# A change to a kernel

A Trainium2 kernel in raw Bass. Each change is traced through the code before it is run; then its result is given, and at the end why.

## The inputs

From the reference program:

~~~python
D_MODEL = 1024
BATCH = 1
SEQ = 256
DEPTH = 1
MIX_WIDTH = D_MODEL
POOL_WIDTH = MIX_WIDTH // 2
POOL_WINDOWS = (2, 4, 8, 16)
N_POOL_GROUPS = len(POOL_WINDOWS)
POOL_GROUP_DIM = POOL_WIDTH // N_POOL_GROUPS
ATTN_WIDTH = MIX_WIDTH - POOL_WIDTH
HEAD_DIM = 64
N_ATTN_HEADS = ATTN_WIDTH // HEAD_DIM
DILATED_BRANCHES = ((128, 1), (512, 4), (2048, 16))
ATTN_BLOCK = 128
IN_WIDTH = POOL_WIDTH + 3 * ATTN_WIDTH
N_REL_BUCKETS = 32
REL_MAX_EXACT = N_REL_BUCKETS // 2
REL_MAX_DISTANCE = 2048
N_EXPERTS = 32
TOP_K = 4
D_EXPERT = D_MODEL
SWIGLU_LIMIT = 7.0
SWIGLU_ALPHA = 1.702
MOE_BLOCK = 128
PLE_DIM = 256
NORM_EPS = 1e-6
NEG_INF = -1e30
DEPTH_2 = 2
EPS = 1e-6
ROPE_THETA = 10000.0
NEG_INF_2 = -1e30
D_FF = 2816
N_BRANCH = 3
MIX_WIDTH_2 = 512
MLA_HEADS = 8
MLA_Q_RANK = 256
MLA_KV_RANK = 128
MLA_NOPE = 64
MLA_ROPE = 32
MLA_V = 64
MLA_QK = MLA_NOPE + MLA_ROPE
ATTN_BLOCK_Q = 128
GDN_HEADS = 4
GDN_DK = 128
GDN_DV = 128
GDN_CONV = 4
GDN_CHUNK = 64
MOBA_HEADS = 8
def setup_inputs(seed=0):
    out = dict(first_inputs(seed))
    for name, value in second_inputs(seed + 1).items():
        if name != "x":
            out[name + "_2"] = value
    return out
def setup_inputs(seed=0):
    import zlib
    import numpy as np
    out = dict(_drawn_inputs(seed))
    spreads = {}
    factors = {'b_gate_up': 8.0,
     'b_down': 8.0,
     'g_ple': 5.631,
     'ffa_norm_2': 4.241,
     'mix_norm_2': 3.331,
     'mla_cq_norm_2': 8.0,
     'mla_ckv_norm_2': 8.0,
     'mla_q_norm_2': 8.0,
     'mla_k_norm_2': 8.0,
     'gdn_out_norm_2': 7.176,
     'moba_q_norm_2': 8.0,
     'moba_k_norm_2': 8.0,
     'ffb_norm_2': 5.158}
    for name, (base, spread) in spreads.items():
        noise = np.random.default_rng([zlib.crc32(name.encode()), seed]).standard_normal(out[name].shape)
        drawn = base * np.exp(spread * noise) if base else spread * noise
        out[name] = jnp.asarray(drawn.astype(out[name].dtype))
    for name, factor in factors.items():
        out[name] = (out[name] * factor).astype(out[name].dtype)
    return out
~~~

## The kernel

This version passes the check below. Parts that the changes do not touch are left out, as marked.

~~~python
import concourse.bass as bass
from concourse import mybir
from concourse.alu_op_type import AluOpType as ALU
from contextlib import ExitStack, contextmanager
from itertools import chain
import numpy as np
F32 = mybir.dt.float32
I32 = mybir.dt.int32
F32R = mybir.dt.float32r
ACT = mybir.ActivationFunctionType
AX = mybir.AxisListType
P = 128
S, D = 256, 1024
NT, KC = S // P, D // P
EPS = 1e-6
NEG = -1e30
H, V = 8, 64
E, TOPK, FE = 32, 4, 1024
# ... lines 19 to 25 stand in the diff
FFN_STEPS = [("in", 0), ("in", 1), ("in", 2)]
for _i in range(4):
    FFN_STEPS += [("in", 2 * _i + 3), ("out", _i), ("in", 2 * _i + 4)]
FFN_STEPS += [("out", 4), ("out", 5)]
MLA_COLS = 424
MIX_HALVES = [("mla", 0), ("mla", 1), ("gdn", 1, 0), ("gdn", 1, 1), ("gdn", 0, 0), ("up", 0), ("up", 1),
# ... lines 32 to 47 left out
LAYERS = 2
# ... lines 49 to 51 left out
    at, out = 0, {}
# ... lines 53 to 63 left out
SILU_TMP, STATS, SCRATCH = 2048, 18804, 19172
RAW_SLOTS, SPLIT_SLOTS = 4, 3
LAYER_COUNT = {
# ... lines 67 to 73 left out
class BankUses:
    def __init__(self, start=(0,) * 8):
        self.count, self.at = list(start), {}
    def add(self, key, bank):
        self.at[key] = (bank, self.count[bank])
        self.count[bank] += 1
class Core:
    def __init__(self, nc, ctx):
        self.nc, self.ctx, self.names = nc, ctx, {}
        sb = lambda name, shape, dt=F32: ctx.enter_context(nc.sbuf_tensor(name, shape, dt))
        self.x = sb("x_res", [P, NT, D])
        self.h = sb("h_rows", [P, NT, D])
        self.const = sb("const", [P, CONST["all"][1]])
        self.fvec = sb("fvec", [P, FVEC["all"][1]])
        self.lvec = sb("lvec", [P, LVEC["all"][1]])
# ... lines 89 to 105 stand in the diff
        self.raw = [sb(f"raw{i}", [P, HALF // 2]) for i in range(RAW_SLOTS)]
        self.w = [[sb(f"w_{part}{i}", [P, HALF], F32R) for i in range(SPLIT_SLOTS)] for part in ("hi", "lo")]
        self.hT2 = [sb(f"hT_{part}", [P, KC, S], F32R) for part in ("hi", "lo")]
        self.act2 = [sb(f"act_{part}", [P, 12, S], F32R) for part in ("hi", "lo")]
    def c(self, name, w=None):
        a, b = CONST[name]
        return self.const[:, a:b]
# ... lines 113 to 118 left out
    def s(self, at, *shape):
        n = int(np.prod(shape))
        v = self.scratch[:, at:at + n]
        if len(shape) == 1:
            return v
        names = "abcd"[:len(shape)]
        return v.rearrange(f"p ({' '.join(names)}) -> p {' '.join(names)}", **dict(zip(names, shape)))
# ... lines 126 to 129 left out
        self.part, self.uses = part, self.parts[part]
    @contextmanager
    def inside(self, part):
        here = self.part
        self.enter(part)
        yield
        self.enter(here)
# ... lines 137 to 142 left out
    def sem(self, name):
        return self.named("layer" if self.part in range(LAYERS) else self.part, name)
    def at(self, name, n):
        before = self.part * LAYER_COUNT[name] if self.part in range(LAYERS) else 0
        return self.sem(name), n + before if before else n
# ... lines 148 to 160 left out
    def borrow(self, eng, key):
        b, k = self.uses.at[key]
        if k:
            eng.wait_ge(self.bank_free[b], k)
        return self.bank[b], self.bank_full[b], self.bank_free[b]
    def filled(self, eng, key):
        b, k = self.uses.at[key]
        eng.wait_ge(self.bank_full[b], k + 1)
        return self.bank[b], self.bank_free[b]
    def evacuated(self, eng, *keys):
        for key in keys:
            b, k = self.uses.at[key]
            eng.wait_ge(self.bank_free[b], k + 1)
def part(bank, *shape):
    n = int(np.prod(shape))
    names = "abc"[:len(shape)]
    return bank[:, 0:n].rearrange(f"p ({' '.join(names)}) -> p {' '.join(names)}", **dict(zip(names, shape)))
def chain_of(eng, sem, count):
    def link(ins):
        count[0] += 1
        ins.then_inc(sem, 1)
        eng.wait_ge(sem, count[0])
# ... lines 183 to 190 left out
def bc(ap, shape):
    return ap.to_broadcast(shape)
def norm_uses(uses, n, banks=(0, 1, 2, 3)):
    for t in range(NT):
        for half in range(2):
# ... lines 196 to 203 left out
def norm_dve(k, dve, link, n, gain, power=0):
# ... lines 205 to 209 left out
    for half in range(2):
        for t in range(NT):
            b, free = k.filled(dve, ("norm", n, t, half))
            nc.vector.tensor_tensor(k.hT[:, 4 * half:4 * half + 4, t * P:(t + 1) * P], part(b, 4, P),
                                    bc(gain[:, 4 * half:4 * half + 4].unsqueeze(2), [P, 4, P]), ALU.mult).then_inc(free, 1)
def norm_pe(k, pe, n):
    nc = k.nc
    for half in range(2):
# ... lines 218 to 223 left out
                last = nc.tensor.transpose(b[:, j * P:(j + 1) * P], k.h[:, t, c * P:(c + 1) * P], k.c("ident"))
            last.then_inc(full, 1)
def hT_written(k, eng, n, halves=(0, 1)):
# ... lines 227 to 235 left out
    for half in range(2):
# ... lines 237 to 260 left out
                    last = nc.tensor.transpose(b[0:d, j * P:(j + 1) * P], a.qk[:, row, :], k.c("ident"))
# ... lines 262 to 284 left out
                    last = nc.tensor.transpose(b[:, at:at + P], a.prob[t][:, h, c * P:(c + 1) * P], k.c("ident"))
            last.then_inc(full, 1)
    for t in range(NT):
        b, full = k.claim(pe, ("oT", n, t))
# ... lines 289 to 317 left out
        b, free = k.filled(dve, ("score", n, t, pair))
# ... lines 319 to 339 left out
        b, free = k.filled(dve, ("oT", n, t))
# ... lines 341 to 348 left out
        b, full = k.claim(pe, key + (t,))
# ... lines 350 to 356 left out
class Splits:
    def __init__(self, k, eng):
        self.k, self.eng, self.done = k, eng, 0
    def to(self, end):
# ... lines 361 to 367 left out
    if half[0] in ("ffn0", "ffn1"):
# ... lines 369 to 389 left out
    layer, at = divmod(i, len(HALVES))
# ... lines 391 to 399 left out
def hi_act(k, act, i):
    if i >= SPLIT_SLOTS:
        act.wait_ge(*half_read(k, i - SPLIT_SLOTS))
    for n, at in pieces(i):
        act.wait_ge(k.later_arrived[n % RAW_SLOTS], 16 * (n // RAW_SLOTS + 1))
        k.nc.scalar.copy(k.w[0][i % SPLIT_SLOTS][:, at], k.raw[n % RAW_SLOTS][:, 0:at.stop - at.start]).then_inc(k.shared("weights_hi"), 1)
def lo_pool(k, pool, i):
    for n, at in pieces(i):
# ... lines 408 to 422 left out
        b, full = k.claim(pe, key)
# ... lines 424 to 435 left out
    for h, half in enumerate(halves):
        w = weights_pe(k, pe, half, 512)
        for t, (b, full) in enumerate(banks):
# ... lines 439 to 448 left out
        for half in range(2):
# ... lines 450 to 453 left out
    st, at = k.s(STATS, 8), columns_half(half)
# ... lines 455 to 460 left out
def lnorm_hi(k, act, n, t, half):
    b, _free = k.filled(act, ("norm", n, t, half))
    k.nc.scalar.copy(k.hT2[0][:, 4 * half:4 * half + 4, t * P:(t + 1) * P], part(b, 4, P)).then_inc(k.sem("hT_hi"), 1)
def lnorm_variance(k, dve, link, n, t):
    V_, st = k.nc.vector, k.s(STATS, 8)
# ... lines 466 to 468 left out
    link(V_.scalar_tensor_tensor(out=first, in0=second, scalar=1.0 / D, in1=first, op0=ALU.mult, op1=ALU.add))
    V_.reciprocal(first, first).then_inc(k.sem("variance_inverse"), 1)
def lnorm_h(k, dve, n, t, half):
    v, at = k.s(STATS, 8)[:, 2 * t:2 * t + 1], columns_half(half)
# ... lines 473 to 478 left out
    b, free = k.filled(dve, ("norm", n, t, half))
# ... lines 480 to 483 left out
    for half in range(2):
        pe.wait_ge(*k.at("h_ready", 4 * n + 2 * t + half + 1))
        b, full = k.claim(pe, ("norm", n, t, half))
        for j in range(4):
            c = 4 * half + j
            last = k.nc.tensor.transpose(b[:, j * P:(j + 1) * P], k.h[:, t, c * P:(c + 1) * P], k.c("ident"))
# ... lines 490 to 517 left out
def lnorm_dve(k, dve, link, n, evacuate, last_first=False):
# ... lines 519 to 538 left out
    for t, half in lo_order(n)[done:]:
# ... lines 540 to 554 left out
        for g, (b, full) in enumerate(banks):
# ... lines 556 to 565 left out
def ffn_out_pe(k, pe, n, u, out):
    nc = k.nc
    pe.wait_ge(*k.at("act_lo", FFN_IN_UNITS * n + min(2 * u + 2, FFN_IN_UNITS)))
    def product(w, c, i, t, v):
        return mm3(nc, out[t, v][0][:, :], [a[:, c % 12, t * P:(t + 1) * P] for a in k.act2],
                   [a[:, i, v * 512:(v + 1) * 512] for a in w], start=(c == 0), stop=(c == FC - 1))
# ... lines 572 to 603 left out
        b, free = k.filled(act, ("gate", n, u))
        k.nc.scalar.activation(silu[:, u % 2, :], b[:, :], ACT.Silu).then_inc(free, 1)
        k.evacuated(act, ("up", n, u))
        at = 2 * u % 12
# ... lines 608 to 615 left out
        b, free = k.filled(dve, ("up", n, u))
# ... lines 617 to 624 left out
    b, free = k.filled(dve, ("ffn_out", n, t, v))
# ... lines 626 to 633 left out
        at = (A_QK, D_QK)[n]
# ... lines 635 to 643 left out
        self.half = (16, 32)[n]
        self.rope_at = (64, 0)[n]
        self.groups = ([(0, 2 * NT)], [(0, NT), (NT, 2 * NT)])[n]
# ... lines 647 to 651 left out
    V_ = k.nc.vector
# ... lines 653 to 661 left out
    V_, (r0, r1) = k.nc.vector, a.groups[g]
# ... lines 663 to 668 left out
    V_, (r0, r1) = k.nc.vector, a.groups[g]
# ... lines 670 to 673 left out
    b, full, _free = k.borrow(dve, ("rope", a.n, 0))
# ... lines 675 to 678 left out
def rope_dve(k, dve, link, a, g):
    V_, (r0, r1) = k.nc.vector, a.groups[g]
# ... lines 681 to 684 left out
    rows = a.qk.rearrange("p (r h) d -> p r h d", h=H)[:, r0:r1]
    x1, x2 = rows[:, :, :, a.rope_at:a.rope_at + a.half], rows[:, :, :, a.rope_at + a.half:a.rope_at + 2 * a.half]
    c1, s2, c2, s1 = (bc(table[:, j, r0:r1].unsqueeze(2), [P, r1 - r0, H, a.half]) for j in range(4))
    first = V_.tensor_tensor(tmp[0], x1, s1, ALU.mult)
# ... lines 689 to 693 left out
    last = V_.tensor_tensor(x2, x2, c2, ALU.mult)
# ... lines 695 to 710 left out
def moba_act(k, act, a, i):
    for t in range(NT):
        b, free = k.filled(act, ("moba", i, t))
        to = a.v[:, t] if i == 2 else a.qk[:, (i * NT + t) * H:(i * NT + t + 1) * H, :]
        k.nc.scalar.copy(to, part(b, H, 64)).then_inc(free, 1)
# ... lines 716 to 726 left out
        for half in range(2):
# ... lines 728 to 730 left out
                last = k.nc.tensor.transpose(b[0:a.d, j * P:(j + 1) * P], a.qk[:, row, :], k.c("ident"))
            last.then_inc(full, 1)
def transposed_act(k, act, a):
    act.wait_ge(*k.at("q_scale", 1))
    for q, t in QKT:
        for half in range(2):
            b, free = k.filled(act, ("qkT", a.n, q, t, half))
            to = a.qkT[0:a.d, q, 4 * half:4 * half + 4, t * P:(t + 1) * P]
            if a.n == 0 and q == 0:
                k.nc.scalar.activation(to, part(b, 4, P)[0:a.d], ACT.Identity, scale=k.s(T_SMALL, 1)[0:a.d]).then_inc(free, 1)
            else:
                k.nc.scalar.copy(to, part(b, 4, P)[0:a.d]).then_inc(free, 1)
# ... lines 743 to 759 left out
    V_, w, per = k.nc.vector, (t + 1) * P, (4, 2)[t]
    b, free = k.filled(dve, ("score", a.n, t, g))
    s = a.prob[t][:, per * g:per * g + per, :]
    mask = bc(k.c("causal")[:, (1 - t) * P:2 * P].unsqueeze(1), [P, per, w])
    V_.scalar_tensor_tensor(out=s, in0=part(b, per, w), scalar=a.d ** -0.5, in1=mask, op0=ALU.mult, op1=ALU.add).then_inc(free, 1)
# ... lines 765 to 774 left out
    V_, w, per = k.nc.vector, (t + 1) * P, (4, 2)[t]
# ... lines 776 to 793 left out
        b, full = k.claim(pe, ("pT", a.n, t, g))
# ... lines 795 to 799 left out
                last = k.nc.tensor.transpose(b[:, at:at + P], a.prob[t][:, h, c * P:(c + 1) * P], k.c("ident"))
# ... lines 801 to 804 left out
        b, free = k.filled(act, ("pT", a.n, t, g))
# ... lines 806 to 809 left out
        b, full = k.claim(pe, ("oT", a.n, t))
# ... lines 811 to 819 left out
        b, free = k.filled(dve, ("oT", a.n, t))
# ... lines 821 to 823 left out
class Gdn:
    def __init__(self, k):
# ... lines 826 to 830 left out
        self.P = k.s(A_QK + 2048, NT, GH, P)
# ... lines 832 to 839 left out
        small = lambda at, *shape: k.s(STATS + 208 + at, *shape)
# ... lines 841 to 849 left out
        last = nc.tensor.matmul(b[:, h * P:(h + 1) * P], lhsT[:, h, :], rhs[:, h, :], start=True, stop=True)
# ... lines 851 to 858 left out
        last = k.nc.scalar.activation(G.cv[:, c, :], b[:, j * S:(j + 1) * S], ACT.Identity, scale=conv[:, c, 3:4])
# ... lines 860 to 863 left out
    b, free = k.filled(dve, ("raw", i, pair))
# ... lines 865 to 881 left out
def gate_logits_act(k, act):
# ... lines 883 to 886 left out
    nc.scalar.activation(G.beta, G.b_in, ACT.Tanh, scale=0.5)
    act.wait_ge(*k.at("ex_ready", 1))
    nc.scalar.activation(G.ln, G.ex, ACT.Ln, bias=1.0).then_inc(k.sem("softplus"), 1)
def gate_logits_dve(k, dve, link):
    G, V_ = Gdn(k), k.nc.vector
# ... lines 892 to 894 left out
    link(V_.scalar_tensor_tensor(out=G.xa, in0=G.xa, scalar=0.0, in1=G.ln, op0=ALU.max, op1=ALU.add))
    V_.tensor_tensor(G.g, G.xa, bc(G.eal.unsqueeze(1), [P, NT, GH]), ALU.mult).then_inc(k.sem("g_ready"), 1)
# ... lines 897 to 906 left out
    b, full = k.claim(pe, ("gc",))
# ... lines 908 to 913 left out
        b, full = k.claim(pe, ("gcB", t))
        nc.tensor.matmul(b[:, :], k.c("ones"), G.gdiag[:, t, :, :], start=True, stop=True).then_inc(full, 1)
def decay_dve(k, dve):
    G, V_ = Gdn(k), k.nc.vector
    b, free = k.filled(dve, ("gc",))
# ... lines 919 to 922 left out
        b, free = k.filled(dve, ("gcB", t))
# ... lines 924 to 942 left out
    b, full = k.claim(pe, ("ss",))
# ... lines 944 to 950 left out
    G, V_ = Gdn(k), k.nc.vector
    b, free = k.filled(dve, ("ss",))
# ... lines 953 to 958 left out
        ins = V_.tensor_tensor(G.bdiag[:, t], same(k, "ident"), heads(G.beta2[:, t, :]), ALU.mult)
# ... lines 960 to 969 left out
        b, full = k.claim(pe, (name, t))
# ... lines 971 to 977 left out
        b, full = k.claim(pe, ("betaB", t))
# ... lines 979 to 983 left out
        b, full = k.claim(pe, key)
        for h in range(GH):
            last = nc.tensor.transpose(b[:, h * P:(h + 1) * P], G.cv[:, c0 + h, t * P:(t + 1) * P], k.c("ident"))
        last.then_inc(full, 1)
def turned_act(k, act):
    G, nc = Gdn(k), k.nc
    for t in range(NT):
        b, free = k.filled(act, ("vT", t))
        nc.scalar.copy(G.v[:, t], part(b, GH, P)).then_inc(free, 1)
# ... lines 993 to 995 left out
    b, free = k.filled(dve, ("kdec",))
    k.nc.vector.tensor_tensor(G.kdec, part(b, GH, P), heads(G.dk), ALU.mult).then_inc(free, 1)
def inner_dve(k, dve, link):
    G, V_ = Gdn(k), k.nc.vector
    dve.wait_ge(*k.at("decay_ready", 2))
    for t in range(NT):
        b, free = k.filled(dve, ("KK", t))
        V_.tensor_tensor(G.m[:, t], part(b, GH, P), G.decay[:, t], ALU.mult).then_inc(free, 1)
    for t in range(NT):
        b, free = k.filled(dve, ("QK", t))
        V_.tensor_tensor(G.qk[:, t], part(b, GH, P), G.decay[:, t], ALU.mult).then_inc(free, 1)
def lower_dve(k, dve, link):
    G, V_ = Gdn(k), k.nc.vector
    for t in range(NT):
        b, free = k.filled(dve, ("betaB", t))
# ... lines 1011 to 1017 left out
    for t in range(NT):
        V_.tensor_tensor(G.XT[:, t], same(k, "ident"), G.XT[:, t], ALU.subtract).then_inc(k.sem("xt_ready"), 1)
# ... lines 1020 to 1022 left out
        b, full = k.claim(pe, ("X", t))
        pe.wait_ge(*k.at("xt_ready", t + 1))
        for h in range(GH):
            last = nc.tensor.transpose(b[:, h * P:(h + 1) * P], G.XT[:, t, h, :], k.c("ident"))
        last.then_inc(full, 1)
def first_level_act(k, act):
    G = Gdn(k)
    for t in range(NT):
        b, free = k.filled(act, ("X", t))
        k.nc.scalar.copy(G.X[:, t], part(b, GH, P)).then_inc(free, 1)
# ... lines 1033 to 1035 left out
        b, full = k.claim(pe, ("P", lev, t))
# ... lines 1037 to 1045 left out
        b, full = k.claim(pe, ("PX", lev, t))
        heads_mm(nc, b, G.P[:, t], G.XT[:, t]).then_inc(full, 1)
def level_dve(k, dve, lev):
    G, V_ = Gdn(k), k.nc.vector
    mask = bc(k.c("levels")[:, lev * P:(lev + 1) * P].unsqueeze(1), [P, GH, P])
    for t in range(NT):
        b, free = k.filled(dve, ("P", lev, t))
# ... lines 1053 to 1059 left out
        b, free = k.filled(dve, ("PX", lev, t))
# ... lines 1061 to 1066 left out
    b, full = k.claim(pe, ("vn", 0))
# ... lines 1068 to 1072 left out
    b, full = k.claim(pe, ("S1",))
    heads_mm(nc, b, G.kdec, G.vn[:, 0]).then_inc(full, 1)
    b, full = k.claim(pe, ("go", 0))
# ... lines 1076 to 1078 left out
    b, full = k.claim(pe, ("KS",))
    heads_mm(nc, b, G.cv[:, GH:2 * GH, P:2 * P], G.S1).then_inc(full, 1)
    b, full = k.claim(pe, ("QS",))
    heads_mm(nc, b, G.cv[:, 0:GH, P:2 * P], G.S1).then_inc(full, 1)
    fill(2)
    b, full = k.claim(pe, ("vn", 1))
# ... lines 1085 to 1089 left out
    b, full = k.claim(pe, ("go", 1))
# ... lines 1091 to 1094 left out
    G, V_ = Gdn(k), k.nc.vector
# ... lines 1096 to 1101 left out
    G, V_ = Gdn(k), k.nc.vector
    b, free = k.filled(dve, ("vn", 0))
    V_.tensor_copy(G.vn[:, 0], part(b, GH, P)).then_inc(free, 1)
    b, free = k.filled(dve, ("S1",))
# ... lines 1106 to 1122 left out
def z_gain_dve(k, dve):
    k.evacuated(dve, ("z", 0), ("z", 1))
    z8 = k.h[:, 0, :].rearrange("p (a n) -> p a n", n=P)
    k.nc.vector.tensor_tensor(z8, z8, bc(k.lv("out_norm").unsqueeze(1), [P, 8, P]), ALU.mult).then_inc(k.sem("z_ready"), 1)
# ... lines 1127 to 1152 left out
def out_turned_act(k, act, t):
    b, _free = k.filled(act, ("goT", t))
    k.nc.scalar.copy(k.act2[0][:, 4:8, t * P:(t + 1) * P], part(b, 4, P)).then_inc(k.sem("go_hi"), 1)
# ... lines 1156 to 1163 left out
def gates_act(k, act, splits, n, q):
    b, free = k.filled(act, ("gates", n, q))
    k.nc.scalar.activation(k.s(GATE_AT[n] + 512 * q, 512), b[:, :], ACT.Tanh, scale=0.5).then_inc(free, 1)
# ... lines 1167 to 1170 left out
def branch_dve(k, dve, link, n, dp):
# ... lines 1172 to 1175 left out
    to = g if n == 0 else b[:, :]
    gated = V_.scalar_tensor_tensor(out=to, in0=g, scalar=1.0, in1=b[:, :], op0=ALU.add, op1=ALU.mult)
# ... lines 1178 to 1198 left out
def wout_pe(k, pe):
    nc = k.nc
    banks = {(t, v): k.claim(pe, ("wout", t, v)) for t in range(NT) for v in range(2)}
    def product(w, h, t, v):
        for c in range(4):
            last = mm3(nc, banks[t, v][0][:, :], [a[:, 4 * h + c, t * P:(t + 1) * P] for a in k.hT2], [a[:, c, :] for a in w],
                       start=(h == 0 and c == 0), stop=(h == 1 and c == 3))
        return last
# ... lines 1207 to 1214 left out
    for t in range(NT):
        for v in range(2):
            product(w[v], 1, t, v).then_inc(banks[t, v][1], 1)
# ... lines 1218 to 1244 left out
def first_part(k, dram, block):
    nc, uses = k.nc, k.parts["first"]
    k.enter("first")
    bias = k.h[:, :, :].rearrange("p t (a n) -> p (t a) n", n=2 * P)
# ... lines 1249 to 1254 left out
    def _(sp):
# ... lines 1256 to 1262 left out
        for u in range(2):
            sp.dma_start(k.ring[u][:, :], dram["first_units"][u]).then_inc(k.arrived[u], 16)
        sp.dma_start(k.scratch[:, F_POOLMAT:F_POOLMAT + POOL_WORDS], dram["poolmat"]).then_inc(k.sem("pool_in"), 16)
        sp.dma_start(w_pool, dram["w_pool"].rearrange("o g c d -> c (o g) d")).then_inc(k.sem("pool_in"), 16)
        for u in range(2, FIRST_UNITS):
            sp.dma_start(k.ring[u][:, :], dram["first_units"][u]).then_inc(k.arrived[u], 16)
# ... lines 1269 to 1273 left out
        for h in range(H):
            src = bass.AP(base.tensor, base.offset + h * DIST, [[1, P], [1, 2 * P]])
            sp.dma_start(bias[:, h, :], src).then_inc(k.sem("bias_loaded"), 16)
        for u in range(EXPERT_UNITS):
            if u == 4:
# ... lines 1279 to 1284 stand in the diff
    @block.tensor
    def _(pe):
        pe.wait_ge(*k.at("const_loaded", 16))
        norm_pe(k, pe, 0)
        b, full = k.claim(pe, ("dist",))
# ... lines 1290 to 1292 left out
        for i in range(4):
            pe.wait_ge(k.arrived[i], 16)
# ... lines 1295 to 1307 left out
        for i in range(4):
            b, full = k.claim(pe, ("flip", i))
            nc.tensor.matmul(b[:, :], k.c("flip"), bias[:, 2 * i:2 * i + 2, :], start=True, stop=True).then_inc(full, 1)
# ... lines 1311 to 1313 left out
        def wout(t, v, chunks):
            if t == 0:
                pe.wait_ge(k.arrived[4 + v], 16)
# ... lines 1317 to 1335 left out
    def _(act):
        norm_act(k, act, 0, (k.sem("x_loaded"), 16))
        for i in range(4):
            for t in range(NT):
                b, free = k.filled(act, ("rows", i, t))
                to = (a.qk[:, t * H:(t + 1) * H, :], a.qk[:, (NT + t) * H:(NT + t + 1) * H, :], a.v[:, t, :, :],
                      u_rows[:, t])[i]
                nc.scalar.copy(to, part(b, *((4, P) if i == 3 else (H, 64)))).then_inc(free, 1)
# ... lines 1344 to 1346 left out
    def _(dve):
# ... lines 1348 to 1362 left out
        for i in range(4):
            b, free = k.filled(dve, ("flip", i))
            nc.vector.tensor_copy(bias[:, 2 * i:2 * i + 2, :], part(b, 2, 2 * P)).then_inc(free, 1)
        k.evacuated(dve, *[("flip", i) for i in range(4)])
        attn_dve(k, dve, link, a, FIRST_D ** -0.5,
                 lambda t, pair: bias[:, 2 * pair:2 * pair + 2, (1 - t) * P:2 * P])
SL = 64
ROUNDS = S // SL
M_XSEL, M_ACT, M_ROWS, M_GU, M_SIG, M_Y = 0, 512, 1024, 2048, 3072, 3584
M_SEL, M_GSEL, M_GSELT, M_ZERO, M_RANK, M_GATE = 4096, 4352, 4608, 4864, 4992, 5250
# ... lines 1373 to 1378 stand in the diff
    for r in range(ROUNDS):
        sp.dma_start(bgu[:, r * E:(r + 1) * E, :], dram["b_gu"]).then_inc(k.sem("b_loaded"), 16)
    sp.dma_start(b_down[0:E, :], dram["b_down"].rearrange("o e d -> (o e) d")).then_inc(k.sem("b_loaded"), 16)
def router_turned_pe(k, pe, t, half):
    b, full = k.claim(pe, ("norm", 0, t, half))
    with k.inside("first"):
        k.evacuated(pe, ("wout", t, half))
    for j in range(4):
        c = 4 * half + j
        last = k.nc.tensor.transpose(b[:, j * P:(j + 1) * P], k.x[:, t, c * P:(c + 1) * P], k.c("ident"))
# ... lines 1389 to 1415 left out
def experts_part(k, dram, block):
# ... lines 1417 to 1419 left out
    full_of = {key: k.sem(f"turn_full_{name}") for key, name in name_of.items()}
    free_of = {key: k.sem(f"turn_free_{name}") for key, name in name_of.items()}
    def turn_claim(pe, key, it):
        pe.wait_ge(free_of[TURN_BEFORE[key]], it + 1)
        return k.bank[TURN_KEYS[key]], full_of[key]
    def turn_filled(eng, key, it):
        eng.wait_ge(full_of[key], it + (2 if key[0] == "gather" else 1))
        return k.bank[TURN_KEYS[key]], free_of[key]
    def turn_evacuated(eng, key, it):
        eng.wait_ge(free_of[key], it + 1)
    xsel, acts, rows, gu = k.s(M_XSEL, KC, SL), k.s(M_ACT, KC, SL), k.s(M_ROWS, 2, 512), k.s(M_GU, 2, 4, P)
    sig, y, sel, gsel, gselT = k.s(M_SIG, 2, 4, SL), k.s(M_Y, 512), k.s(M_SEL, NT, P), k.s(M_GSEL, NT, P), k.s(M_GSELT, NT, P)
    rank, gate, bgu = k.s(M_RANK, NT, TURNS), k.s(M_GATE, NT, TURNS), k.s(M_BGU, ROUNDS * E, 16)
    b_down = k.s(M_BDOWN, D)
    small = lambda at, *shape: k.s(M_ROUTE + at, *shape)
    logits, chosen, ex, raw = (small(64 * i, NT, E) for i in range(4))
# ... lines 1436 to 1461 stand in the diff
    def _(pe):
        k.enter("moe")
        for t in range(NT):
            for v in range(2):
# ... lines 1466 to 1468 left out
                nc.tensor.matmul(b[:, :], y[0:E, 0:P], y[0:E, :], start=True, stop=False)
# ... lines 1470 to 1483 left out
        def gather(banks, first=0):
            for half, (b, full) in enumerate(banks, first):
                for j in range(4):
                    c = 4 * half + j
                    for t in range(NT):
                        last = nc.tensor.matmul(b[:, j * P:(j + 1) * P], k.h[:, t, c * P:(c + 1) * P], sel[:, t, :],
                                                start=(t == 0), stop=(t == 1))
                last.then_inc(full, 1)
        pe.wait_ge(*k.at("sel_ready", 1))
        k.evacuated(pe, ("count",), ("logits", 0))
        gather([(k.bank[0], full_of["gather", 0])])
        b, full = k.claim(pe, ("gateT",))
        pe.wait_ge(*k.at("gate_ready", 1))
        for t in range(NT):
            last = nc.tensor.transpose(b[0:E, t * P:(t + 1) * P], gate[:, t, 0:E], k.c("ident"))
# ... lines 1499 to 1508 stand in the diff
                                            start=start and c == 0, stop=stop and c == 3)
            return last
        def scatter(last=False):
            for t in range(NT):
                for v in range(2):
                    half, b = slice(v * SL, (v + 1) * SL), 4 + 2 * t + v
                    ins = nc.tensor.matmul(k.bank[b][:, :], gselT[half, t, :], y[half, :], start=False, stop=last)
                    if last:
                        ins.then_inc(k.bank_full[b], 1)
        def transposed(half, it):
            b, full = turn_claim(pe, ("gu", half), it)
            turn_evacuated(pe, ("rows", half), it)
# ... lines 1521 to 1553 stand in the diff
        for t in range(NT):
            for v in range(2):
                nc.tensor.matmul(k.bank[4 + 2 * t + v][:, :], gateT[0:E, t, :], b_down[0:E, v * 512:(v + 1) * 512], start=False, stop=False)
        for key in (("selT",), ("y",)):
            turn_evacuated(pe, key, turns)
        scatter(last=True)
        with k.inside("ple"):
            ple_first_pe(k, pe)
    @block.scalar
    def _(act):
        k.enter("moe")
        nc.scalar.activation(st[:, 6:7], k.c("ones")[:, 0:1], ACT.Sqrt)
        for t in range(NT):
            for half in range(2):
                with k.inside("first"):
                    k.evacuated(act, ("wout", t, half))
                nc.scalar.activation(k.h[:, t, columns_half(half)], k.x[:, t, columns_half(half)], ACT.Square,
                                     accum_out=st[:, 2 * t + half:2 * t + half + 1]).then_inc(k.sem("ss_ready"), 1)
            act.wait_ge(*k.at("variance_inverse", t + 1))
            nc.scalar.activation(st[:, 2 * t:2 * t + 1], st[:, 2 * t:2 * t + 1], ACT.Sqrt).then_inc(k.sem("norm_rstd"), 1)
        nc.scalar.activation(st[:, 6:7], k.c("ones")[:, 0:1], ACT.Exp)
        act.wait_ge(*k.at("centred", 1))
# ... lines 1576 to 1593 stand in the diff
        link = chain_of(dve, k.dve_step, k.linked)
        gain = k.f("g_ffn")
        k.enter("moe")
        def x_sum(t, v):
            with k.inside("first"):
# ... lines 1599 to 1601 left out
        def hT_of(t, half):
            b, free = k.filled(dve, ("norm", 0, t, half))
            V_.tensor_tensor(k.hT[:, 4 * half:4 * half + 4, t * P:(t + 1) * P], part(b, 4, P),
                             bc(gain[:, 4 * half:4 * half + 4].unsqueeze(2), [P, 4, P]), ALU.mult).then_inc(free, 1)
# ... lines 1606 to 1630 left out
        V_.memset(gselT, 0.0).then_inc(free_of["selT",], 1)
# ... lines 1632 to 1656 left out
        def select(out, col, gated, done):
            for t in range(NT):
                g = gate[:, t, col] if gated else None
                ins = V_.tensor_scalar(out[:, t, :], k.c("slot"), rank[:, t, col], g, ALU.is_equal,
                                       *((ALU.mult,) if gated else ()))
            ins.then_inc(k.sem(done), 1)
# ... lines 1663 to 1667 left out
        for r in range(ROUNDS):
            ins = V_.tensor_tensor(gate[:, :, r * E:(r + 1) * E], ex, wide(den), ALU.mult)
        ins.then_inc(k.sem("gate_ready"), 1)
        b, free = k.filled(dve, ("count",))
        V_.tensor_reduce(count, b[:, 0:E], AX.X, ALU.max).then_inc(free, 1)
        k.evacuated(dve, ("count",))
        for r in range(1, ROUNDS):
# ... lines 1675 to 1681 stand in the diff
                             bc(gain[:, 4 * half:4 * half + 4].unsqueeze(2), [P, 4, SL]), ALU.mult).then_inc(free, 1)
        for half in range(2):
# ... lines 1684 to 1714 stand in the diff
    uses = BankUses(start)
    for t in range(NT):
        for v in range(2):
            uses.add(("proj", v, t), 2 * t + v)
    norm_uses(uses, 0, (4, 5, 6, 7))
# ... lines 1720 to 1723 left out
def ple_weights_sync(k, sp, dram):
    for v in range(2):
        sp.dma_start(k.s(PLE_W[v], UNIT), dram["ple_units"][v]).then_inc(k.sem(f"ple_arrived{v}"), 16)
def ple_proj_sync(k, sp, dram):
    words = PLE_WORDS[2]
    sp.dma_start(k.ring[0][:, 0:words], dram["ple_units"][2, :, 0:words]).then_inc(k.sem("proj_arrived"), 16)
# ... lines 1730 to 1771 left out
def ple_sigmoid_act(k, act, t, v):
# ... lines 1773 to 1775 left out
    k.nc.scalar.activation(k.s(PLE_SG, NT, D)[:, t, columns_half(v)], b[:, :], ACT.Sigmoid, scale=rstd).then_inc(free, 1)
# ... lines 1777 to 1785 left out
def ple_root_act(k, act, t):
    both = ple_sums(k)[2][:, 2 * t:2 * t + 2]
    act.wait_ge(*k.at("variance_inverse", t + 1))
    k.nc.scalar.activation(both, both, ACT.Sqrt).then_inc(k.sem("norm_rstd"), 1)
# ... lines 1790 to 1826 left out
def ple_variance_dve(k, dve, link, t):
    V_ = k.nc.vector
    sum1, sum2, both, first, scale = ple_sums(k)
# ... lines 1830 to 1856 left out
def ple_dve(k, dve, link):
# ... lines 1858 to 1865 left out
    for t in range(NT):
        for half in range(2):
            b, free = k.filled(dve, ("norm", 0, t, half))
            V_.tensor_tensor(k.s(PLE_HT, KC, S)[:, 4 * half:4 * half + 4, t * P:(t + 1) * P], part(b, 4, P),
                             bc(gain[:, 4 * half:4 * half + 4].unsqueeze(2), [P, 4, P]), ALU.mult).then_inc(free, 1)
# ... lines 1871 to 2070 left out
def layer_act(k, act, splits, x_ready):
# ... lines 2072 to 2099 left out
    for t in range(NT):
        for i in range(2):
            b, free = k.filled(act, ("q", t, i))
            nc.scalar.copy(mla.qk[:, t * H + 4 * i:t * H + 4 * i + 4, :], part(b, 4, MLA_D)).then_inc(free, 1)
    splits.past(("up", 0))
    for t in range(NT):
        for i in range(2):
# ... lines 2107 to 2109 left out
            nc.scalar.copy(mla.v[:, t, 4 * i:4 * i + 4, :], part(b, 4, P)[:, :, 64:P]).then_inc(free, 1)
# ... lines 2111 to 2190 left out
def layer_dve(k, dve, link, x_pieces):
# ... lines 2192 to 2222 left out
    for t, (b, free) in enumerate(mla_bank):
        r = (NT + t) * H
        V_.tensor_copy(mla.qk[:, r:r + H, 64:96], bc(b[:, 384:416].unsqueeze(1), [P, H, 32])).then_inc(free, 1)
# ... lines 2226 to 2393 left out
def layer_parts(i, l):
# ... lines 2395 to 2409 left out
    for n, name in enumerate(("ffa", "ffb")):
        both = ffn_parts(i[f"{name}_w_in_2"][l], i[f"{name}_w_out_2"][l])
# ... lines 2412 to 2435 left out
def layout(i):
# ... lines 2437 to 2442 left out
    ple = [chunked(i["w_ple_gate"][0][:, 512 * v:512 * (v + 1)]) for v in range(2)] + [chunked(i["w_ple_proj"][0])]
# ... lines 2444 to 2478 left out
~~~

## The check

Each version is built for the chip and then run in the instruction-level simulator with its race detector on. The run must end, and the outputs must be finite and agree with the reference within bounds. A version can fail by a data race, a semaphore race, a deadlock, NaN or inf, wrong values, a read of memory that it has not written, or a refusal by the build. The simulator fills memory that was never written with NaN and refuses most reads of bytes that still belong to an earlier tile.

## Change 1, to the kernel above

~~~diff
--- before.py
+++ after.py
@@ -19,7 +19,7 @@
 DFF = 2816
 FC = DFF // P
 UNIT = 4096
-SLOTS = 6
+SLOTS, EXTRA_SLOTS = 6, 2
 FIRST_UNITS, PLE_UNITS, EXPERT_UNITS = 6, 3, 6
 FFN_IN_UNITS, FFN_OUT_UNITS = FC // 2, 6
 PLE_WORDS = [UNIT, UNIT, UNIT // 2]
@@ -89,17 +89,17 @@
         self.scratch = sb("scratch", [P, SCRATCH])
         self.bank = [ctx.enter_context(nc.psum_tensor(f"bank{b}", [P, 512], F32)) for b in range(8)]
         sem = lambda name: ctx.enter_context(nc.semaphore(name))
-        self.arrived = [sem(f"weights_arrived{i}") for i in range(SLOTS)]
+        self.arrived = [sem(f"weights_arrived{i}") for i in range(SLOTS + EXTRA_SLOTS)]
         self.stored = sem("output_stored")
         self.later_arrived = [sem(f"later_weights_arrived{i}") for i in range(RAW_SLOTS)]
         self.bank_full = [sem(f"bank_full{b}") for b in range(8)]
         self.bank_free = [sem(f"bank_free{b}") for b in range(8)]
         self.dve_step = sem("dve_step")
-        self.pool = [sem(f"stage{i}") for i in range(126)]
+        self.pool = [sem(f"stage{i}") for i in range(124)]
         self.clear = range(self.later_arrived[0].num, self.pool[-1].num + 1)
     def first_memory(self, ctx):
         sb = lambda name, shape, dt=F32: ctx.enter_context(self.nc.sbuf_tensor(name, shape, dt))
-        self.ring = [sb(f"ring{i}", [P, UNIT]) for i in range(SLOTS)]
+        self.ring = [sb(f"ring{i}", [P, UNIT]) for i in range(SLOTS)] + [self.s(at, UNIT) for at in PLE_W]
         self.hT = sb("hT", [P, KC, S])
     def layer_memory(self, ctx):
         sb = lambda name, shape, dt=F32: ctx.enter_context(self.nc.sbuf_tensor(name, shape, dt))
@@ -1279,6 +1279,8 @@
                 k.filled(sp, ("oT", 0, 1))
                 with k.inside("moe"):
                     moe_biases_sync(k, sp, dram)
+                for slot in range(SLOTS, SLOTS + EXTRA_SLOTS):
+                    sp.dma_start(k.ring[slot], dram["expert_units"][slot]).then_inc(k.arrived[slot], 16)
             b, n = uses.at[("rows", u, 1) if u < 4 else ("wout", 1, u - 4)]
             sp.wait_ge(k.bank_full[b], n + 1)
             sp.dma_start(k.ring[u][:, :], dram["expert_units"][u]).then_inc(k.arrived[u], 16)
@@ -1373,6 +1375,7 @@
 M_BGU, M_BDOWN, M_ROUTE = 5508, 7556, 8580
 LIMIT, ALPHA = 7.0, 1.702
 TURNS = ROUNDS * E + 1
+GROUP, GROUP_UNITS = 4, 24
 BIG = 1e30
 def moe_biases_sync(k, sp, dram):
     bgu, b_down = k.s(M_BGU, ROUNDS * E, 16), k.s(M_BDOWN, D)
@@ -1436,26 +1439,37 @@
     best, at_u, at_f = small(256, NT, 8), small(272, NT, 8).bitcast(mybir.dt.uint32), small(288, NT, 8)
     den = small(550, NT)
     count, gateT, more = small(552, 1), small(560, NT, P), small(556, ROUNDS)
-    turns_i = small(553, 1).bitcast(I32)
+    turns_i, groups_i, groups = small(553, 1).bitcast(I32), small(554, 1).bitcast(I32), small(555, 1)
+    last_i, last_f = small(816, 1).bitcast(I32), small(817, 1)
     st = k.s(STATS, 8)
     wide = lambda ap: bc(ap.unsqueeze(2), [P, NT, E])
     def turns_of(eng):
         eng.wait_ge(*k.at("turns_ready", 1))
-        return eng.value_load(turns_i[0:1, 0:1], min_val=E, max_val=ROUNDS * E)
+        turns = eng.value_load(turns_i[0:1, 0:1], min_val=E, max_val=ROUNDS * E)
+        return turns, eng.value_load(groups_i[0:1, 0:1], min_val=E // GROUP, max_val=ROUNDS * E // GROUP)
     @block.sync
     def _(sp):
         k.enter("moe")
-        turns = turns_of(sp)
-        with sp.Fori(0, turns - 1) as it:
-            for u in range(EXPERT_UNITS):
-                turn_filled(sp, (("rows", 0), ("rows", 1), ("y",))[u // 2], it)
-                sp.sem_inc(k.sem("unit_released"), 1)
-                nxt = ((it + 1) & (E - 1)) * EXPERT_UNITS + u
-                sp.dma_start(k.ring[u][:, :], dram["expert_units"][bass.ds(nxt, 1)].rearrange("o p n -> (o p) n"))\
-                    .then_inc(k.arrived[u], 16)
-        sp.wait_ge(full_of["rows", 0], turns)
+        sp.wait_ge(*k.at("turns_ready", 1))
+        last = sp.value_load(last_i[0:1, 0:1], min_val=E // GROUP - 1, max_val=ROUNDS * E // GROUP - 1)
+        def load(group, m):
+            ahead = SLOTS + EXTRA_SLOTS + m
+            turn_filled(sp, (("rows", 0), ("rows", 1), ("y",))[m % EXPERT_UNITS // 2], group * GROUP + m // EXPERT_UNITS)
+            sp.sem_inc(k.sem("unit_released"), 1)
+            nxt = ((group * GROUP + ahead // EXPERT_UNITS) & (E - 1)) * EXPERT_UNITS + ahead % EXPERT_UNITS
+            slot = ahead % (SLOTS + EXTRA_SLOTS)
+            to = k.ring[slot] if slot >= SLOTS else k.ring[slot][:, :]
+            sp.dma_start(to, dram["expert_units"][bass.ds(nxt, 1)].rearrange("o p n -> (o p) n")).then_inc(k.arrived[slot], 16)
+        with sp.Fori(0, last) as group:
+            for m in range(GROUP_UNITS):
+                load(group, m)
+        for m in range(GROUP_UNITS - SLOTS - EXTRA_SLOTS):
+            load(last, m)
+        sp.wait_ge(full_of["y",], last * GROUP + (GROUP - 1))
         with k.inside("ple"):
             ple_proj_sync(k, sp, dram)
+        sp.wait_ge(full_of["y",], last * GROUP + GROUP)
+        with k.inside("ple"):
             ple_weights_sync(k, sp, dram)
             ple_small_sync(k, sp, dram)
     @block.tensor
@@ -1499,10 +1513,13 @@
         last.then_inc(full, 1)
         gather([(k.bank[1], full_of["gather", 1])], 1)
         k.evacuated(pe, ("rank", 0), ("gateT",))
-        turns = turns_of(pe)
-        def product(u, it, b, lhsT, start, stop):
-            pe.wait_ge(k.arrived[u], (it + 2) * 16)
-            w = k.ring[u][:, :].rearrange("p (c g n) -> p c g n", c=4, g=2)
+        turns, groups_n = turns_of(pe)
+        def product(u, group, turn, b, lhsT, start, stop):
+            at = turn * EXPERT_UNITS + u
+            slot, before = at % (SLOTS + EXTRA_SLOTS), at // (SLOTS + EXTRA_SLOTS)
+            pe.wait_ge(k.arrived[slot], group * (16 * GROUP_UNITS // (SLOTS + EXTRA_SLOTS)) + 16 * (before + (2 if slot < SLOTS else 1)))
+            unit = k.ring[slot] if slot >= SLOTS else k.ring[slot][:, :]
+            w = unit.rearrange("p (c g n) -> p c g n", c=4, g=2)
             for c in range(4):
                 for g in range(2):
                     last = nc.tensor.matmul(b[g * SL:(g + 1) * SL, :], lhsT[:, c, :], w[:, c, g, :],
@@ -1521,33 +1538,35 @@
             for j in range(4):
                 last = nc.tensor.transpose(b[:, j * P:(j + 1) * P], rows[:, half, j * P:(j + 1) * P], k.c("ident"))
             last.then_inc(full, 1)
-        with pe.Fori(0, turns) as it:
-            for half in range(2):
-                turn_evacuated(pe, ("gather", half), it)
-            b, full = turn_claim(pe, ("rows", 0), it)
-            product(0, it, b, xsel[:, 0:4, :], True, False)
-            product(1, it, b, xsel[:, 4:8, :], False, True).then_inc(full, 1)
-            turn_evacuated(pe, ("selT",), it)
-            turn_evacuated(pe, ("y",), it)
-            scatter()
-            b, full = turn_claim(pe, ("rows", 1), it)
-            product(2, it, b, xsel[:, 0:4, :], True, False)
-            transposed(0, it)
-            product(3, it, b, xsel[:, 4:8, :], False, True).then_inc(full, 1)
-            pe.wait_ge(*k.at("sel_ready", it + 2))
-            gather([turn_claim(pe, ("gather", 0), it)], 0)
-            transposed(1, it)
-            gather([turn_claim(pe, ("gather", 1), it)], 1)
-            pe.wait_ge(*k.at("gsel_ready", it + 1))
-            b, full = turn_claim(pe, ("selT",), it)
-            for t in range(NT):
-                last = nc.tensor.transpose(b[:, t * P:(t + 1) * P], gsel[:, t, :], k.c("ident"))
-            last.then_inc(full, 1)
-            b, full = turn_claim(pe, ("y",), it)
-            pe.wait_ge(*k.at("act_ready", it * 2 + 1))
-            product(4, it, b, acts[:, 0:4, :], True, False)
-            pe.wait_ge(*k.at("act_ready", it * 2 + 2))
-            product(5, it, b, acts[:, 4:8, :], False, True).then_inc(full, 1)
+        with pe.Fori(0, groups_n) as group:
+            for turn in range(GROUP):
+                it = group * GROUP + turn
+                for half in range(2):
+                    turn_evacuated(pe, ("gather", half), it)
+                b, full = turn_claim(pe, ("rows", 0), it)
+                product(0, group, turn, b, xsel[:, 0:4, :], True, False)
+                product(1, group, turn, b, xsel[:, 4:8, :], False, True).then_inc(full, 1)
+                turn_evacuated(pe, ("selT",), it)
+                turn_evacuated(pe, ("y",), it)
+                scatter()
+                b, full = turn_claim(pe, ("rows", 1), it)
+                product(2, group, turn, b, xsel[:, 0:4, :], True, False)
+                transposed(0, it)
+                product(3, group, turn, b, xsel[:, 4:8, :], False, True).then_inc(full, 1)
+                pe.wait_ge(*k.at("sel_ready", it + 2))
+                gather([turn_claim(pe, ("gather", 0), it)], 0)
+                transposed(1, it)
+                gather([turn_claim(pe, ("gather", 1), it)], 1)
+                pe.wait_ge(*k.at("gsel_ready", it + 1))
+                b, full = turn_claim(pe, ("selT",), it)
+                for t in range(NT):
+                    last = nc.tensor.transpose(b[:, t * P:(t + 1) * P], gsel[:, t, :], k.c("ident"))
+                last.then_inc(full, 1)
+                b, full = turn_claim(pe, ("y",), it)
+                pe.wait_ge(*k.at("act_ready", it * 2 + 1))
+                product(4, group, turn, b, acts[:, 0:4, :], True, False)
+                pe.wait_ge(*k.at("act_ready", it * 2 + 2))
+                product(5, group, turn, b, acts[:, 4:8, :], False, True).then_inc(full, 1)
         for half in range(2):
             turn_evacuated(pe, ("gather", half), turns)
         pe.wait_ge(*k.at("b_loaded", 16 * (ROUNDS + 1)))
@@ -1576,18 +1595,20 @@
         nc.scalar.activation(ex, ex, ACT.Exp).then_inc(k.sem("exp_ready"), 1)
         b, free = k.filled(act, ("gateT",))
         nc.scalar.copy(gateT[0:E], part(b, NT, P)[0:E]).then_inc(free, 1)
-        turns = turns_of(act)
-        with act.Fori(0, turns) as it:
-            for half in range(2):
-                b, free = turn_filled(act, ("rows", half), it)
-                nc.scalar.copy(rows[:, half, :], b[:, :]).then_inc(free, 1)
-                act.wait_ge(*k.at("clamped", it * 2 + (half + 1)))
-                nc.scalar.activation(sig[:, half], gu[:, half, :, 0:SL], ACT.Sigmoid, scale=ALPHA)\
-                    .then_inc(k.sem("sig_ready"), 1)
-            b, free = turn_filled(act, ("selT",), it)
-            nc.scalar.copy(gselT, part(b, NT, P)).then_inc(free, 1)
-            b, free = turn_filled(act, ("y",), it)
-            nc.scalar.copy(y, b[:, :]).then_inc(free, 1)
+        turns, groups_n = turns_of(act)
+        with act.Fori(0, groups_n) as group:
+            for turn in range(GROUP):
+                it = group * GROUP + turn
+                for half in range(2):
+                    b, free = turn_filled(act, ("rows", half), it)
+                    nc.scalar.copy(rows[:, half, :], b[:, :]).then_inc(free, 1)
+                    act.wait_ge(*k.at("clamped", it * 2 + (half + 1)))
+                    nc.scalar.activation(sig[:, half], gu[:, half, :, 0:SL], ACT.Sigmoid, scale=ALPHA)\
+                        .then_inc(k.sem("sig_ready"), 1)
+                b, free = turn_filled(act, ("selT",), it)
+                nc.scalar.copy(gselT, part(b, NT, P)).then_inc(free, 1)
+                b, free = turn_filled(act, ("y",), it)
+                nc.scalar.copy(y, b[:, :]).then_inc(free, 1)
     @block.vector
     def _(dve):
         V_ = nc.vector
@@ -1675,7 +1696,11 @@
             V_.tensor_scalar(more[:, r - 1:r], count, float(SL * r), float(E), ALU.is_gt, ALU.mult)
         link(V_.memset(more[:, ROUNDS - 1:], float(E)))
         link(V_.tensor_reduce(count, more, AX.X, ALU.add))
-        V_.tensor_copy(turns_i, count).then_inc(k.sem("turns_ready"), 1)
+        V_.tensor_copy(turns_i, count)
+        V_.tensor_scalar(groups, count, 1.0 / GROUP, None, ALU.mult)
+        link(V_.tensor_scalar(last_f, count, 1.0 / GROUP, -1.0, ALU.mult, ALU.add))
+        V_.tensor_copy(last_i, last_f)
+        V_.tensor_copy(groups_i, groups).then_inc(k.sem("turns_ready"), 1)
         dve.wait_ge(*k.at("gate_ready", 1))
         def take(half, b, free):
             V_.tensor_tensor(xsel[:, 4 * half:4 * half + 4, :], part(b, 4, P)[:, :, 0:SL],
@@ -1684,31 +1709,33 @@
             dve.wait_ge(full_of["gather", half], 1)
             take(half, k.bank[half], free_of["gather", half])
         dve.wait_ge(*k.at("b_loaded", 16 * (ROUNDS + 1)))
-        turns = turns_of(dve)
-        with dve.Fori(0, turns) as it:
-            turn_evacuated(dve, ("selT",), it)
-            select(gsel, bass.ds(it, 1), True, "gsel_ready")
-            select(sel, bass.ds(it + 1, 1), False, "sel_ready")
-            bias = bgu[:, bass.ds(it, 1), :].rearrange("p o (h j g) -> p (o h) j g", h=2, g=2)
-            step = k.sem("swiglu_step")
-            for half in range(2):
-                b, free = turn_filled(dve, ("gu", half), it)
-                both = gu[:, half].rearrange("p j (g n) -> p (j g) n", g=2)
-                wide_bias = bias[:, half].rearrange("p j g -> p (j g)").unsqueeze(2)
-                V_.tensor_tensor(both, b[:, :].rearrange("p (a n) -> p a n", n=SL), bc(wide_bias, [P, 8, SL]), ALU.add)\
-                    .then_inc(free, 1)
-                turn_evacuated(dve, ("gu", half), it)
-                V_.tensor_scalar(both, both, LIMIT, None, ALU.min).then_inc(k.sem("clamped"), 1)
-                dve.wait_ge(*k.at("clamped", it * 2 + (half + 1)))
-                g, up = gu[:, half, :, 0:SL], gu[:, half, :, SL:P]
-                V_.tensor_scalar(up, up, -LIMIT, 1.0, ALU.max, ALU.add).then_inc(step, 1)
-                dve.wait_ge(step, it * 4 + (2 * half + 1))
-                V_.tensor_tensor(up, up, g, ALU.mult).then_inc(step, 1)
-                dve.wait_ge(step, it * 4 + (2 * half + 2))
-                dve.wait_ge(*k.at("sig_ready", it * 2 + (half + 1)))
-                V_.tensor_tensor(acts[:, 4 * half:4 * half + 4, :], up, sig[:, half], ALU.mult).then_inc(k.sem("act_ready"), 1)
-                take(half, *turn_filled(dve, ("gather", half), it))
-            dve.wait_ge(*k.at("act_ready", it * 2 + 2))
+        turns, groups_n = turns_of(dve)
+        with dve.Fori(0, groups_n) as group:
+            for turn in range(GROUP):
+                it = group * GROUP + turn
+                turn_evacuated(dve, ("selT",), it)
+                select(gsel, bass.ds(it, 1), True, "gsel_ready")
+                select(sel, bass.ds(it + 1, 1), False, "sel_ready")
+                bias = bgu[:, bass.ds(it, 1), :].rearrange("p o (h j g) -> p (o h) j g", h=2, g=2)
+                step = k.sem("swiglu_step")
+                for half in range(2):
+                    b, free = turn_filled(dve, ("gu", half), it)
+                    both = gu[:, half].rearrange("p j (g n) -> p (j g) n", g=2)
+                    wide_bias = bias[:, half].rearrange("p j g -> p (j g)").unsqueeze(2)
+                    V_.tensor_tensor(both, b[:, :].rearrange("p (a n) -> p a n", n=SL), bc(wide_bias, [P, 8, SL]), ALU.add)\
+                        .then_inc(free, 1)
+                    turn_evacuated(dve, ("gu", half), it)
+                    V_.tensor_scalar(both, both, LIMIT, None, ALU.min).then_inc(k.sem("clamped"), 1)
+                    dve.wait_ge(*k.at("clamped", it * 2 + (half + 1)))
+                    g, up = gu[:, half, :, 0:SL], gu[:, half, :, SL:P]
+                    V_.tensor_scalar(up, up, -LIMIT, 1.0, ALU.max, ALU.add).then_inc(step, 1)
+                    dve.wait_ge(step, it * 4 + (2 * half + 1))
+                    V_.tensor_tensor(up, up, g, ALU.mult).then_inc(step, 1)
+                    dve.wait_ge(step, it * 4 + (2 * half + 2))
+                    dve.wait_ge(*k.at("sig_ready", it * 2 + (half + 1)))
+                    V_.tensor_tensor(acts[:, 4 * half:4 * half + 4, :], up, sig[:, half], ALU.mult).then_inc(k.sem("act_ready"), 1)
+                    take(half, *turn_filled(dve, ("gather", half), it))
+                dve.wait_ge(*k.at("act_ready", it * 2 + 2))
 PLE_SG, PLE_HT, PLE_GAINS, PLE_BOTH = 0, 2048, 4096, 6144
 PLE_W = (9408, 13504)
 def ple_uses(start):
~~~

### Trace

**1. Hunks in order.**
- Constants: `EXTRA_SLOTS = 2`.
- Core: `arrived` has 8 semaphores, and the pool goes from 126 to 124 names. `ring` gains `self.s(at, UNIT)` for `PLE_W`, which is scratch 9408..17600.
- First part, sync: two DMAs of expert units 6 and 7 into those views at `u == 4`.
- `GROUP, GROUP_UNITS = 4, 24`.
- Experts scalars: `groups_i`, `groups`, `last_i` and `last_f` in `M_ROUTE`; `turns_of` returns two values.
- Sync: `load(group, m)`, a loop to `last`, a tail of 16 loads, and later PLE waits.
- PE: `product` indexes slots modulo 8; the loop runs over groups with four unrolled turns.
- ACT and DVE: the same regrouping. DVE also computes the new counts.

**2. Do the ring views and the other names exist when used?** `self.scratch` is made in `__init__`. `first_memory` is a separate method, and `PLE_W` is a module global read at call time. `s(at, 4096)` has one dimension, so it returns `self.scratch[:, at:at + n]`, a [128, 4096] access pattern. The code uses `k.ring[slot]` bare for slots 6 and 7 and `[:, :]` below, so each form matches its object. 13504 + 4096 = 17600 lies under `STATS` at 18804. The tensors do not grow.

**3. Does any expert buffer overlap 9408..17600?** `M_BGU` is 5508 + 4·32·16 = 7556. `M_BDOWN` adds 1024, giving 8580, which is `M_ROUTE`. The highest new word is 8580 + 817 = 9397, below 9408. Within `M_ROUTE`, `den` is 550..551, `count` 552, `turns_i` 553, `groups_i` 554, `groups` 555, `more` 556..559 and `gateT` 560..815. Words 816 and 817 follow. No printed buffer collides.

**4. Are the new counts right and written before they are loaded?** `count` sums three values that are 0 or 32, plus 32, so turns is 32, 64, 96 or 128. Times 0.25 gives groups of 8, 16, 24 or 32, and minus 1 gives `last` of 7, 15, 23 or 31. All are exact in fp32 and inside the declared bounds. The forms `tensor_scalar(..., None, ...)` and two-operation with immediates also stand in printed code.

Could `groups` be read stale? The Trainium skill warns that the DRAIN after every DVE op does not protect a same-engine read after write. Here `groups` is followed by `link(... last_f ...)`, which increments and waits, so both of the next copies read settled words: DVE is strict FIFO, and the wait is on the later instruction. `turns_ready` sits on the last of the three integer copies, so in FIFO order it covers `turns_i` and `last_i` too. The sync engine waits for `turns_ready` before loading `last_i`.

**5. Arrival counts.** Slots 0..5 receive a first unit (16) and an expert unit (32). Slots 6 and 7 receive only the extra DMA (16).
- Group 0, turn 0, u=0: at=0, wait 32. Correct.
- Turn 1, u=0: at=6, slot 6, before=0, wait 16. Correct, and it holds unit 6, expert 1 unit 0.
- Turn 1, u=2: at=8, slot 0, before=1, wait 48.
- Turn 3, u=5: at=23, slot 7, before=2, wait 48.
- Group 1, turn 0, u=0: 48 + 32 = 80 on slot 0. Its loads are 16, 32, then 48, 64 and 80 for units 8, 16 and 24. Correct.
- Slot 6 in group 1, at=6: 48 + 16 = 64, being units 6, 14, 22 and 30. Correct.

Since 24 is divisible by 8, every slot gets three loads per group, and the step of 48 holds for a middle group and the last.

**6. Does each load wait for the reader of its slot?** `load(group, m)` brings unit 24·group + 8 + m into slot m % 8, whose previous unit is 24·group + m, that is turn m // 6, unit m % 6. For m=0 the wait is `rows 0` of that turn, whose increment hangs on product 1, after product 0. For m=5 it is `y`, on product 5. For m=8: turn 1, unit 2, `rows 1`, incremented after product 3. Each is the bank that ends the product reading that slot. PE matmuls complete in program order, so the increment covers the earlier product as well. Only one DMA per slot is in flight: the reader waited on the earlier arrival before the next issue.

**7. First and last trips of the loads, and the index.** m=0, group 0: ahead 8, nxt = (0+1)·6 + 2 = 8. m=23: ahead 31, nxt = 5·6 + 1 = 31. Group 7 in a second round: (28 + 5) & 31 = 1, which wraps to expert 1. With last = 7, the loop covers units 8..175 and the tail, m=0..15, covers 176..191. PE consumes 8·24 = 192 units. None is missing and none is surplus. The tail calls `load(last, m)` with the loaded value in place of a loop variable, which the same expressions accept.

**8. Can the sync engine and PE lock each other?** The first eight units need no action from the expert part's sync block. Unit 8 needs only `rows 0` of turn 0, which needs units 0 and 1. After that, every load depends on a product eight units earlier. No cycle forms. The removed wait on `rows 0` at `turns` is replaced by the `y` waits.

**9. PLE loads over the ring.** `ple_proj_sync` writes slot 0. Its last reader is at=16 in the last group, turn 2, u=4. `full_of["y",]` reaching last·4 + 3 means that turn's product 5 finished. Closed by `sp.wait_ge(full_of["y",], last * GROUP + (GROUP - 1))`. `PLE_W` holds slots 6 and 7, last read at 22 and 23: turn 3, units 4 and 5. `last * GROUP + GROUP` covers them. `ple_small_sync` is now issued after a stronger wait than before, because PE finishes `rows 0` before `y`.

**10. The regrouped bodies.** `it = group * GROUP + turn` runs 0..127 at most; `it + 1` reaches 128, inside `TURNS = 129`. Waits such as `it * 2 + (half + 1)` and `step` at `it * 4 + ...` keep the same values in each turn. Instructions within a turn keep their order. After the PE loop, `turns` still serves `turn_evacuated`, and 4·groups equals it exactly.

**11. Extra DMAs in the first part.** They are issued after `k.filled(sp, ("oT", 0, 1))`. Does anything of the first part still use scratch 9408..17600 then? PE's last attention product is done by that wait, so its transposed probabilities and `v` are dead. The `F_*` offsets and the consumers of the pool and output rows are left out, so a live buffer cannot be placed there. Likewise, the pool of 124 names against the number used cannot be counted; the total of semaphores is unchanged. Neither gives a printed conflict.

**12. Weighing.** Ring arithmetic, release waits, tail count and PLE overwrites all agree. The riskiest new access is the early DMA into `PLE_W` while the first part finishes, held by `k.filled(sp, ("oT", 0, 1))`. Next is the `PLE_W` overwrite, closed by `last * GROUP + GROUP`. If a fault remains, it would be a race on first-part scratch. The forecast is that the version passes.

Verdict before the run: it passes the check (chance of passing: 79 in 100).

### Result

The version passed the check. It also gave the right result on a Trainium2 chip.

## Why change 1 passed

A near version was refused by the build:

~~~text
negative_wait: it waits on a semaphore against a negative constant, or a register that may be negative, for which a chip waits for ever: leave such a wait out: ['SP_tmp_1036', 'SP_tmp_1092', 'SP_tmp_934', 'SP_tmp_978']
~~~

From that version to this one:

~~~diff
--- before.py
+++ after.py
@@ -1441,4 +1441,5 @@
     count, gateT, more = small(552, 1), small(560, NT, P), small(556, ROUNDS)
     turns_i, groups_i, groups = small(553, 1).bitcast(I32), small(554, 1).bitcast(I32), small(555, 1)
+    last_i, last_f = small(816, 1).bitcast(I32), small(817, 1)
     st = k.s(STATS, 8)
     wide = lambda ap: bc(ap.unsqueeze(2), [P, NT, E])
@@ -1450,5 +1451,6 @@
     def _(sp):
         k.enter("moe")
-        turns, groups_n = turns_of(sp)
+        sp.wait_ge(*k.at("turns_ready", 1))
+        last = sp.value_load(last_i[0:1, 0:1], min_val=E // GROUP - 1, max_val=ROUNDS * E // GROUP - 1)
         def load(group, m):
             ahead = SLOTS + EXTRA_SLOTS + m
@@ -1459,13 +1461,13 @@
             to = k.ring[slot] if slot >= SLOTS else k.ring[slot][:, :]
             sp.dma_start(to, dram["expert_units"][bass.ds(nxt, 1)].rearrange("o p n -> (o p) n")).then_inc(k.arrived[slot], 16)
-        with sp.Fori(0, groups_n - 1) as group:
+        with sp.Fori(0, last) as group:
             for m in range(GROUP_UNITS):
                 load(group, m)
         for m in range(GROUP_UNITS - SLOTS - EXTRA_SLOTS):
-            load(groups_n - 1, m)
-        sp.wait_ge(full_of["y",], turns - 1)
+            load(last, m)
+        sp.wait_ge(full_of["y",], last * GROUP + (GROUP - 1))
         with k.inside("ple"):
             ple_proj_sync(k, sp, dram)
-        sp.wait_ge(full_of["y",], turns)
+        sp.wait_ge(full_of["y",], last * GROUP + GROUP)
         with k.inside("ple"):
             ple_weights_sync(k, sp, dram)
@@ -1696,5 +1698,7 @@
         link(V_.tensor_reduce(count, more, AX.X, ALU.add))
         V_.tensor_copy(turns_i, count)
-        link(V_.tensor_scalar(groups, count, 1.0 / GROUP, None, ALU.mult))
+        V_.tensor_scalar(groups, count, 1.0 / GROUP, None, ALU.mult)
+        link(V_.tensor_scalar(last_f, count, 1.0 / GROUP, -1.0, ALU.mult, ALU.add))
+        V_.tensor_copy(last_i, last_f)
         V_.tensor_copy(groups_i, groups).then_inc(k.sem("turns_ready"), 1)
         dve.wait_ge(*k.at("gate_ready", 1))
~~~

The change's most fragile place, as the near version shows, is the sync engine's tail: after the loop it loads the last sixteen units with register-valued waits, `turn_filled(..., group * GROUP + m // EXPERT_UNITS)`. The near version passed `groups_n - 1` there and waited on `turns - 1`. Its build was refused with `negative_wait`: a wait against a register that may be negative, for which a chip waits for ever. That rule comes from the message. The values were never negative, since groups is at least 8 and turns at least 32, so the refusal concerns what the builder can prove.

The lines that differ replace the subtraction. DVE now computes `last_f` as count/4 − 1, and sync loads it with `min_val=E // GROUP - 1`, that is 7. Every wait on it is then a sum of non-negative terms: `last * GROUP + (GROUP - 1)`, `last * GROUP + GROUP` and the tail's. The message names four registers without their lines; likely they are `turns - 1` and the tail's three values, for m // 6 of 0, 1 and 2. The kernel before the change used `turns - 1` only as a loop bound, not as a wait.

The rest holds by count: with last 7, the loop loads units 8 to 175 and the tail 176 to 191, against 192 consumed.

The trace in hindsight. The forecast was right. Steps 5 to 7 and 9 decided it, and their ring counts, tail count and PLE waits recount correctly.

Step 7's "which the same expressions accept" was a guess about the builder: the near version used the same expressions with `groups_n - 1` and was refused. Step 4 noted the declared bounds but did not tie them to the waits.

Step 8's "every load depends on a product eight units earlier" is incomplete for even m: unit 8 waits for `rows 0`, incremented on product 1, so it also depends on the product seven units earlier. No cycle follows.

Step 11 rested on left-out lines. The result settles in the simulator that the early loads race with nothing in scratch, and that 124 names suffice. The version also gave the right result on a chip.

To carry over. When a loop's last trips are peeled and their semaphore waits use a register minus a constant, check that the builder can bound the wait below by zero, for example by loading the reduced count with its own `min_val`.
